# A change to a kernel

A Trainium2 kernel in raw Bass for eight cores. Each change is traced through the code before it is run; then its result is given, and at the end why.

## The inputs

From the reference program:

~~~python
D_MODEL = 2048
BATCH = 4
SEQ = 2048
DEPTH = 1
HEAD_DIM = 128
MEM_LEN = 256
ATT_GROUPS = ((128, 1), (512, 4), (2048, 16))
ATT_HEADS_PER_GROUP = 4
N_ATT_GROUPS = len(ATT_GROUPS)
ATT_WIDTH = N_ATT_GROUPS * ATT_HEADS_PER_GROUP * HEAD_DIM
ATT_OUT_WIDTH = ATT_HEADS_PER_GROUP * HEAD_DIM
ATT_BLOCK = 128
HG_HEADS = 8
HG_KEY = 128
HG_VAL = 128
HG_WIDTH = HG_HEADS * HG_KEY
HG_CHUNK = 64
N_BRANCH = 2
IN_WIDTH = 3 * ATT_WIDTH + 4 * HG_WIDTH + N_BRANCH * D_MODEL
CROSS_HEADS = 4
CROSS_WIDTH = CROSS_HEADS * HEAD_DIM
D_FF = int(math.ceil(8 * D_MODEL / 3 / 256) * 256)
RMS_EPS = 1e-6
kernel_name = "hybrid_dilated_attn_hgrn2_gated_block"
def setup_inputs(seed: int = 0) -> dict:
    key = jax.random.key(seed)
    ks = jax.random.split(key, 20)
    nrm = lambda k, shape, fan_in: jax.random.normal(k, shape, jnp.float32) * (fan_in ** -0.5)
    gain = lambda k, shape: 1.0 + 0.02 * jax.random.normal(k, shape, jnp.float32)
    return {
        "x": jax.random.normal(ks[0], (BATCH, SEQ, D_MODEL), jnp.float32),
        "mem": jax.random.normal(ks[1], (BATCH, MEM_LEN, D_MODEL), jnp.float32),
        "ln_mix_w": gain(ks[2], (DEPTH, D_MODEL)),
        "w_in": nrm(ks[3], (DEPTH, D_MODEL, IN_WIDTH), D_MODEL),
        "hg_norm_w": gain(ks[4], (DEPTH, HG_VAL)),
        "hg_lower_bounds": 0.1 * jax.random.normal(ks[5], (DEPTH + 1, HG_WIDTH), jnp.float32),
        "w_branch_a": nrm(ks[6], (DEPTH, ATT_OUT_WIDTH, D_MODEL), ATT_OUT_WIDTH),
        "w_branch_b": nrm(ks[7], (DEPTH, HG_WIDTH, D_MODEL), HG_WIDTH),
        "w_out": nrm(ks[8], (DEPTH, D_MODEL, D_MODEL), D_MODEL),
        "ln_cross_w": gain(ks[9], (DEPTH, D_MODEL)),
        "ln_mem_w": gain(ks[10], (DEPTH, D_MODEL)),
        "wq_cross": nrm(ks[11], (DEPTH, D_MODEL, CROSS_WIDTH), D_MODEL),
        "wkv_cross": nrm(ks[12], (DEPTH, D_MODEL, 2 * CROSS_WIDTH), D_MODEL),
        "wo_cross": nrm(ks[13], (DEPTH, CROSS_WIDTH, D_MODEL), CROSS_WIDTH),
        "ln_ffn_w": gain(ks[14], (DEPTH, D_MODEL)),
        "w1": nrm(ks[15], (DEPTH, D_MODEL, D_FF), D_MODEL),
        "w3": nrm(ks[16], (DEPTH, D_MODEL, D_FF), D_MODEL),
        "w2": nrm(ks[17], (DEPTH, D_FF, D_MODEL), D_FF),
        "ln_final_w": gain(ks[18], (D_MODEL,)),
    }
~~~

## The kernel

This version passes the check below. Parts that the changes do not touch are left out, as marked.

~~~python
import numpy as np
from contextlib import ExitStack
import concourse.bass as bass
import concourse.mybir as mybir
from concourse.bass_utils import run_bass_kernel_spmd
F32 = mybir.dt.float32
BF16 = mybir.dt.bfloat16
AF = mybir.ActivationFunctionType
ALU = mybir.AluOpType
ENGS = ("pe", "act", "dve", "pool", "sp")
D = 2048
T = 1024
EPS = 1e-6
NW = 7
SCALE = 128.0 ** -0.5
class Op:
    __slots__ = ("eng", "fn", "dma", "idx", "eidx", "deps", "seq", "dsem", "dval", "has_dep")
    def __init__(self, eng, fn, dma):
        self.eng = eng
        self.fn = fn
        self.dma = dma
# ... lines 22 to 34 left out
class Prog:
# ... lines 36 to 42 left out
    def op(self, eng, fn, reads=(), writes=(), dma=False):
        reads = flat(reads)
        writes = flat(writes)
# ... lines 46 to 50 left out
        o.idx = len(self.ops)
# ... lines 52 to 83 left out
    def pe(self, fn, reads=(), writes=()):
        return self.op("pe", fn, reads, writes)
    def act(self, fn, reads=(), writes=()):
        return self.op("act", fn, reads, writes)
    def dve(self, fn, reads=(), writes=()):
        return self.op("dve", fn, reads, writes)
    def pool(self, fn, reads=(), writes=()):
        return self.op("pool", fn, reads, writes)
    def dma(self, q, fn, reads=(), writes=()):
        return self.op(q, fn, reads, writes, dma=True)
    def emit(self, stack):
# ... lines 95 to 121 left out
        def run(ename, eng):
            waited_e = {e: 0 for e in ENGS}
            waited_d = [0] * self.N_DMA_SEMS
            for o in by_eng[ename]:
# ... lines 126 to 134 left out
                for e, v in need_e.items():
                    if v > waited_e[e]:
                        eng.wait_ge(esem[e], v)
                        waited_e[e] = v
                for d, v in need_d.items():
                    if v > waited_d[d]:
                        eng.wait_ge(dsems[d], v)
# ... lines 142 to 147 left out
            if ename == "sp":
                for d in range(self.N_DMA_SEMS):
                    if dtot[d] > waited_d[d]:
                        eng.wait_ge(dsems[d], dtot[d])
# ... lines 152 to 156 left out
def sl(start, n, step=1):
    return slice(start, start + (n - 1) * step + 1, step)
def build():
    nc = bass.Bass("TRN2", target_bir_lowering=False)
    def din(name, shape):
        return nc.dram_tensor(name, shape, F32, kind="ExternalInput").ap()
    xo = din("xo", [T, D])
    xp = din("xp", [T, D])
    memb = din("memb", [256, D])
# ... lines 166 to 169 left out
    w_bb = din("w_bb", [1024, D])
    w_out = din("w_out", [D, D])
    wq_c = din("wq_c", [D, 512])
    wkv_c = din("wkv_c", [D, 1024])
    wo_c = din("wo_c", [512, D])
    w1 = din("w1", [D, 5632])
# ... lines 176 to 184 stand in the diff
    w_in_v = kview(w_in)
    with ExitStack() as st:
        P = Prog(nc)
        def sb(name, shape, dt):
            return st.enter_context(nc.sbuf_tensor(name, shape, dt))
        def ps(name, shape, dt):
            return st.enter_context(nc.psum_tensor(name, shape, dt))
        hT = sb("hT", [128, 2, 16, 1024], BF16)
# ... lines 193 to 200 stand in the diff
        dummy = sb("dummyk", [128, 8], F32)
        rsv = sb("rsv", [128, 32], F32)
        tmp4 = sb("tmp4", [128, 2048], F32)
        tmpf = [tmp4[:, i * 512:(i + 1) * 512] for i in range(4)]
        hgnw = sb("hgnw", [128, 1], F32)
        hgl = sb("hgl", [128, 16], F32)
        epsc = sb("epsc", [128, 1], F32)
        hgc = sb("hgc", [128, 24], F32)
        hdl = [sb("hdl%d" % i, [128, 16], F32) for i in range(2)]
# ... lines 210 to 233 stand in the diff
        P.dve(lambda e: e.tensor_tensor(out=hgl[:, 0:8], in0=hgl[:, 8:16], in1=hgl[:, 0:8], op=ALU.subtract),
              reads=["hgl"], writes=["hgl"])
        P.act(lambda e: e.activation(out=hgl[:, 0:8], in_=hgl[:, 0:8], func=AF.Exp), reads=["hgl"], writes=["hgl"])
        P.dve(lambda e: e.tensor_scalar(out=hgl[:, 0:8], in0=hgl[:, 0:8], scalar1=1.0, scalar2=None, op0=ALU.add),
              reads=["hgl"], writes=["hgl"])
        P.dve(lambda e: e.reciprocal(out=hgl[:, 0:8], in_=hgl[:, 0:8]), reads=["hgl"], writes=["hgl"])
# ... lines 240 to 252 left out
        def wload(src, a, b):
            k = wslot()
            dst = wbuf[k][:, 0:a * b].rearrange("p (a b) -> p a b", a=a)
            wdma(k, dst, src)
            return dst, ("w", k)
        pre = {}
        def prefetch(name, fn):
            if name not in pre:
                pre[name] = fn()
        def take(name, fn):
            if name not in pre:
                pre[name] = fn()
            return pre.pop(name)
        def mm(out, lhsT, rhs, start, stop, reads, writes, skip=False):
            P.pe(lambda e: e.matmul(out, lhsT, rhs, start=start, stop=stop, skip_group_check=skip), reads=reads, writes=writes)
        evc = [0]
        def evac(out, in_, reads, writes, eng=None):
            if eng is None:
                eng = "act" if evc[0] % 2 == 0 else "dve"
                evc[0] += 1
            if eng == "act":
                P.act(lambda e: e.copy(out=out, in_=in_), reads=reads, writes=writes)
            elif eng == "dve":
# ... lines 276 to 324 stand in the diff
            half = w0 // 1024
            c0 = w0 % 1024
# ... lines 327 to 391 stand in the diff
            qcol = g * 512 + hh * 128
            kcol = 1536 + g * 512 + hh * 128
            vcol = 3072 + g * 512 + hh * 128
            wdma(k, qk[:, :, 0, :], w_in_v[:, :, qcol:qcol + 128])
            wdma(k, qk[:, :, 1, :], w_in_v[:, :, kcol:kcol + 128])
            wv_, wvk = wload(w_in_v[:, :, vcol:vcol + 128], 16, 128)
            return qk, ("w", k), wv_, wvk
        HG_COL = {"f": 5632, "i": 6656, "q": 4608, "g": 7680}
        def hg_load(hp, nm):
            c0 = HG_COL[nm] + hp * 256
            return wload(w_in_v[:, :, c0:c0 + 256], 16, 256)
        def mg_load(cp):
# ... lines 404 to 407 left out
            wdma(k, wa, kview(w_ba)[:, :, cp * 256:(cp + 1) * 256])
            wdma(k, wb, kview(w_bb)[:, :, cp * 256:(cp + 1) * 256])
# ... lines 410 to 566 stand in the diff
            hgd[0] += 1
            return i
        BA, BT, BKV = 3, 4, (5, 6)
        BOS = (7, 2)
        TT = PB[BT][:, :].bitcast(BF16)
        def slot(u):
# ... lines 573 to 590 left out
        def hg_key(u):
# ... lines 592 to 594 left out
                t = {"A": F(0, 1), "B": F(2, 3), "K": F(4, 5), "kl": G(0, 1), "klT": G(2, 3), "v": G(4, 5)}
            else:
# ... lines 597 to 603 stand in the diff
            d = slot(u)
            s = d["s"]
            K = hg_key(u)
            (fw, fk), (iw, ik), (qw, qk_), (gw, gk) = W
            c1 = hgc[:, 8 + h:9 + h]
            def proj(w, wk, half, th, dst, key, fn, scale, span=0):
                b = hbank()
                hk = hkeys(half * 1024 + th * 512, half * 1024 + th * 512 + 512)
                for kc in range(16):
                    mm(PB[b][:, :], w[:, kc, j * 128:(j + 1) * 128], hT[:, half, kc, th * 512:(th + 1) * 512],
                       kc == 0, kc == 15, [wk] + hk, [("ps", b)])
                    if kc % 4 == 3 and kc < 15:
                        yield 4 * MM512
                P.act(lambda e: e.activation(out=dst, in_=PB[b][:, :], func=fn, scale=scale),
                      reads=[("ps", b), "Rfree2"], writes=[K(key)])
                yield 4 * MM512
            def vproj(half, t0, n):
                for g in range(n // 4):
# ... lines 622 to 631 left out
                    dst = d["v"][:, g * 512:(g + 1) * 512]
# ... lines 633 to 646 left out
        def hg_ew(u):
# ... lines 648 to 650 left out
            K = hg_key(u)
            c0, c1, nc1 = hgc[:, h:h + 1], hgc[:, 8 + h:9 + h], hgc[:, 16 + h:17 + h]
# ... lines 653 to 681 left out
        def hg_ew2(u):
            h, kind = divmod(u, 3)
            d = slot(u)
            K = hg_key(u)
# ... lines 686 to 699 left out
        def hg_side(u):
# ... lines 701 to 703 left out
            K = hg_key(u)
# ... lines 705 to 719 left out
                P.dve(lambda e: e.tensor_copy(out=U[:], in_=PB[BA][:, 0:128]), reads=[("ps", BA)], writes=[uk])
# ... lines 721 to 728 left out
            for i in range(4):
                P.pe(lambda e, i=i: e.transpose(out=TT[:, i * 128:(i + 1) * 128], in_=d["ke"][:, i * 128:(i + 1) * 128],
                                                identity=ident), reads=[K("ke"), "cb"], writes=[("ps", BT)])
# ... lines 732 to 738 left out
            for c in range(8):
                i, r0 = c // 2, (c % 2) * 64
# ... lines 741 to 745 left out
                P.dve(lambda e, c=c: e.tensor_scalar(out=d["T"][:, c, :], in0=U[:], scalar1=gv[:, c:c + 1], scalar2=None,
                                                     op0=ALU.mult), reads=[uk, ("hgv", u % 2)], writes=[K("T")])
# ... lines 748 to 763 left out
        def hg_rms(u):
# ... lines 765 to 769 left out
            K = hg_key(u)
            BO = BOS[u % 2]
            P.act(lambda e: e.activation(out=d["r"], in_=tmpf[u % 2][:, :], func=AF.Ln, scale=1.0 / 128, bias=epsc[:, 0:1]),
                  reads=[("tmpf", u % 2), "epsc"], writes=[K("r")])
            P.act(lambda e: e.activation(out=d["r"], in_=d["r"], func=AF.Exp, scale=-0.5), reads=[K("r")], writes=[K("r")])
            P.dve(lambda e: e.scalar_tensor_tensor(out=d["on"], in0=PB[BO][:, :], scalar=hgnw[:, 0:1], in1=d["r"],
                                                   op0=ALU.mult, op1=ALU.mult),
# ... lines 777 to 792 stand in the diff
        Wp = None
        for u in range(NU):
            h, kind = divmod(u, 3)
            hp = h // 2
            if u % 6 == 0:
                Wp = [take(("hg", hp, nm), lambda nm=nm: hg_load(hp, nm)) for nm in ("f", "i", "q", "g")]
                if hp < 3:
                    for nm in ("f", "i", "q"):
# ... lines 801 to 807 stand in the diff
        XOLD = {0: [("hgf", i) for i in range(4)], 1: [("hgf", 4), ("hgf", 5)] + HB(0), 2: HB(0) + HB(1), 3: HB(1) + HB(2),
                4: HB(2), 5: [("oh", h, th) for h in range(4) for th in range(2)],
                6: [("oh", h, th) for h in range(4, 8) for th in range(2)], 7: ["o_attT"]}
        def x_load(t):
            P.dma("sp", lambda e: e.dma_start(out=xs[:, t, :], in_=xo[t * 128:(t + 1) * 128, :]),
                  writes=[("x", t, i) for i in range(4)] + XOLD[t])
        def load_row(i):
            k = wslot()
            dst = wbuf[k][:, :].bitcast(F32)
            P.dma("sp", lambda e: e.dma_start(out=dst, in_=lnw[i:i + 1, :].broadcast_to([128, D])), writes=[("w", k)])
            return dst, ("w", k)
# ... lines 819 to 832 stand in the diff
            tsl = slice(th * 512, (th + 1) * 512)
            hk = hkeys(1024 + th * 512, 1024 + (th + 1) * 512)
            for i, (gw, gk) in enumerate(((ga, gak), (gb, gbk))):
                b = nbank()
                for kc in range(16):
                    mm(PB[b][:, :], gw[:, kc, (c % 2) * 128:(c % 2 + 1) * 128], hT[:, 1, kc, tsl], kc == 0, kc == 15,
# ... lines 839 to 863 left out
        for cp in range(8):
            W = take(("mg", cp), lambda: mg_load(cp))
# ... lines 866 to 913 left out
        def scale_x(t, out, row, rk, wkeys, c0=0, n=D):
# ... lines 915 to 1104 left out
        for (fb, W, j) in ((0, W0, 0), (0, W0, 1), (1, W1, 0), (1, W1, 1)):
            ffn_up(fb, W, j, 1)
        use_banks(0, 1, 2, 3, 4, 5, 6, 7)
        for fp in range(NFB // 2 - 2):
            for fb in (2 * fp + 2, 2 * fp + 3):
                W = ffn_load(fb)
# ... lines 1111 to 1118 left out
        for fb in (NFB - 2, NFB - 1):
            W = ffn_load(fb)
# ... lines 1121 to 1141 left out
                store(t - 1, 1024, 1024)
        rstd_x(7)
        for i in range(4):
# ... lines 1145 to 1168 stand in the diff
    x = np.asarray(inputs["x"], np.float32)
    mem = np.asarray(inputs["mem"], np.float32)
# ... lines 1171 to 1177 stand in the diff
        "hg_nw": np.ascontiguousarray(inputs["hg_norm_w"], np.float32).reshape(128, 1),
        "w_ba": np.ascontiguousarray(inputs["w_branch_a"][0], np.float32),
        "w_bb": np.ascontiguousarray(inputs["w_branch_b"][0], np.float32),
        "w_out": np.ascontiguousarray(inputs["w_out"][0], np.float32),
        "wq_c": np.ascontiguousarray(inputs["wq_cross"][0], np.float32),
        "wkv_c": np.ascontiguousarray(inputs["wkv_cross"][0], np.float32),
        "wo_c": np.ascontiguousarray(inputs["wo_cross"][0], np.float32),
        "w1": np.ascontiguousarray(inputs["w1"][0], np.float32),
# ... lines 1186 to 1207 stand in the diff
def kernel(**inputs):
    if "nc" not in _NC_CACHE:
# ... lines 1210 to 1212 left out
    res = run_bass_kernel_spmd(nc, in_maps, core_ids=list(range(8)))
# ... lines 1214 to 1218 left out
~~~

## The check

Each version is built for the chip and then run in the instruction-level simulator with its race detector on. The run must end, and the outputs must be finite and agree with the reference within bounds. A version can fail by a data race, a semaphore race, a deadlock, NaN or inf, wrong values, a read of memory that it has not written, or a refusal by the build. The simulator fills memory that was never written with NaN and refuses most reads of bytes that still belong to an earlier tile. The race detector takes semaphore waits and drains, with what follows from them, as order. Queue order serves between TensorE's matmuls and transposes, except in the row-tile case below; on another engine it does not order a compute instruction's write after an earlier compute instruction's read, whatever the distance. It also counts as data races, when nothing orders them, two engines on one PSUM bank and 32-partition quadrant, reads included; two matmuls from different row tiles of one tiling mode into one bank and quadrant; and two Pool instructions in which different Q7 cores both read or both write the same 16 partitions, the cores being counted from each operand's start partition. A wait on an engine's compute instruction covers its earlier compute instructions. Most reads of SBUF or PSUM bytes last written under another tensor's name are refused, padding included.

## Change 1, to the kernel above

~~~diff
--- before.py
+++ after.py
@@ -176,9 +176,8 @@
     w3 = din("w3", [D, 5632])
     w2 = din("w2", [5632, D])
     lnw = din("lnw", [5, D])
-    pmk = din("pmk", [128, 2])
     cst = din("cst", [128, 1024])
-    cstb = din("cstb", [128, 1024])
+    cstb = din("cstb", [128, 1152])
     y = nc.dram_tensor("y", [T, D], F32, kind="ExternalOutput").ap()
     def kview(w):
         return w.rearrange("(kc p) n -> p kc n", p=128)
@@ -193,8 +192,7 @@
         R = sb("R", [128, 16384], F32)
         wbuf = [sb("wb%d" % i, [128, 4096], BF16) for i in range(NW)]
         cf = sb("cf", [128, 1024], F32)
-        cb = sb("cb", [128, 1024], BF16)
-        pm = sb("pm", [128, 2], F32)
+        cb = sb("cb", [128, 1152], BF16)
         kcT = sb("kcT", [128, 4, 256], BF16)
         vc = sb("vc", [128, 2, 512], BF16)
         ssv = sb("ssv", [128, 32], F32)
@@ -210,24 +208,19 @@
         hgv = [sb("hgv%d" % i, [128, 8], F32) for i in range(2)]
         hU = [sb("hU%d" % i, [128, 128], F32) for i in range(2)]
         PB = [ps("P%d" % i, [128, 512], F32) for i in range(8)]
-        TBk = [PB[6][:, :].bitcast(BF16), PB[7][:, 0:256].bitcast(BF16)]
-        CSB = PB[7][:, 256:512]
         Hprev = hT[:, 0].rearrange("p a b -> p (a b)")
         xs = R[:].rearrange("p (t d) -> p t d", t=8)
         def Rb(a, b):
             return R[:, a:b].bitcast(BF16)
         P.dma("sp", lambda e: e.dma_start(out=cf[:], in_=cst), writes=["cf"])
-        P.dma("sp", lambda e: e.dma_start(out=pm[:], in_=pmk), writes=["pm"])
         P.dma("pool", lambda e: e.dma_start(out=cb[:], in_=cstb), writes=["cb"])
         scm = cf[:, 0:512]
         onesf = cf[:, 512:1024]
         ident = cb[:, 0:128]
-        M01 = cb[:, 128:384]
-        M2 = cb[:, 384:448]
-        MBLK = cb[:, 448:576]
-        ones = cb[:, 576:704]
-        MP2 = cb[:, 704:832]
-        MO2 = cb[:, 832:960]
+        MBLK = cb[:, 128:256]
+        ones = cb[:, 256:384]
+        MSK = cb[:, 384:896]
+        MSK2 = cb[:, 896:1152]
         P.dma("sp", lambda e: e.dma_start(out=hgnw[:], in_=hg_nw), writes=["hgnw"])
         P.dve(lambda e: e.memset(epsc[:], EPS), writes=["epsc"])
         P.dma("sp", lambda e: e.dma_start(out=hgl[:], in_=hg_lb), writes=["hgl"])
@@ -276,49 +269,6 @@
                 P.dve(lambda e: e.tensor_copy(out=out, in_=in_), reads=reads, writes=writes)
             else:
                 P.pool(lambda e: e.tensor_copy(out=out, in_=in_), reads=reads, writes=writes)
-        pbc = [0]
-        npb = [5]
-        def pbank():
-            i = pbc[0] % npb[0]
-            pbc[0] += 1
-            if npb[0] == 7 and i >= 5:
-                i += 1
-            return i
-        tbc = [0]
-        def norm_tile(src, src_key, lnwb, hn, junk, idx, dst_fn, dst_keys, out_f32=None):
-            P.act(lambda e: e.activation(out=junk, in_=src, func=AF.Square, accum_out=ssv[:, idx:idx + 1]),
-                  reads=[src_key], writes=["junk", ("ss", idx)])
-            P.dve(lambda e: e.tensor_scalar(out=rsv[:, idx:idx + 1], in0=ssv[:, idx:idx + 1], scalar1=1.0 / D, scalar2=EPS,
-                                            op0=ALU.mult, op1=ALU.add),
-                  reads=[("ss", idx)], writes=[("rs", idx)])
-            P.act(lambda e: e.activation(out=rsv[:, idx:idx + 1], in_=rsv[:, idx:idx + 1], func=AF.Sqrt),
-                  reads=[("rs", idx)], writes=[("rs", idx)])
-            P.dve(lambda e: e.reciprocal(out=rsv[:, idx:idx + 1], in_=rsv[:, idx:idx + 1]),
-                  reads=[("rs", idx)], writes=[("rs", idx)])
-            if out_f32 is not None:
-                out_ap, out_key = out_f32
-                P.dve(lambda e: e.scalar_tensor_tensor(out=out_ap, in0=src, scalar=rsv[:, idx:idx + 1], in1=lnwb,
-                                                       op0=ALU.mult, op1=ALU.mult),
-                      reads=[src_key, ("rs", idx), "lnwb"], writes=[out_key])
-                return
-            hn_ap, hn_key = hn
-            P.dve(lambda e: e.scalar_tensor_tensor(out=hn_ap, in0=src, scalar=rsv[:, idx:idx + 1], in1=lnwb,
-                                                   op0=ALU.mult, op1=ALU.mult),
-                  reads=[src_key, ("rs", idx), "lnwb"], writes=[hn_key])
-            for r4 in range(4):
-                slot = tbc[0] % 2
-                tbc[0] += 1
-                for j in range(4):
-                    kc = r4 * 4 + j
-                    o_ap = TBk[slot][:, j * 128:(j + 1) * 128]
-                    i_ap = hn_ap[:, kc * 128:(kc + 1) * 128]
-                    P.pe(lambda e, o_ap=o_ap, i_ap=i_ap: e.transpose(out=o_ap, in_=i_ap, identity=ident),
-                         reads=[hn_key, "cb"], writes=[("ps", 6 + slot)])
-                evac(dst_fn(r4 * 4), TBk[slot][:, 0:512].rearrange("p (a b) -> p a b", a=4),
-                     reads=[("ps", 6 + slot)], writes=dst_keys)
-        def load_lnw(i, lnwb):
-            P.dma("sp", lambda e: e.dma_start(out=lnwb, in_=lnw[i:i + 1, :].broadcast_to([128, D])),
-                  writes=["lnwb"])
         def hkeys(w0, w1_):
             return [("h", t) for t in range(w0 // 128, (w1_ - 1) // 128 + 1)]
         def hw(kc, w0, n, step=1):
@@ -327,65 +277,77 @@
             if step == 1:
                 return hT[:, half, kc, c0:c0 + n]
             return hT[:, half, kc, sl(c0, n, step)]
-        xst = [R[:, 0:2048], R[:, 2048:4096]]
-        hnA = [(Rb(4096, 5120), "hn0"), (Rb(5120, 6144), "hn1")]
-        junkA = Rb(6144, 7168)
-        lnwbA = R[:, 8192:10240]
-        mnT = Rb(10240, 12288).rearrange("p (a b) -> p a b", a=16)
-        load_lnw(2, lnwbA)
-        for mt in range(2):
-            s = mt % 2
-            P.dma("sp", lambda e, s=s, mt=mt: e.dma_start(out=xst[s], in_=memb[mt * 128:(mt + 1) * 128, :]),
-                  writes=[("xst", s)])
-            norm_tile(xst[s], ("xst", s), lnwbA, hnA[s], junkA, mt,
-                      lambda kc0, mt=mt: mnT[:, kc0:kc0 + 4, mt * 128:(mt + 1) * 128], ["mnT"])
+        o_attT = Rb(14336, 16384).rearrange("p (h n) -> p h n", h=4)
+        acc = R[:, 12288:14336].rearrange("p (a n) -> p a n", a=2)
+        mnT = Rb(14336, 16384).rearrange("p (a b) -> p a b", a=16)
+        row0 = R[:, 3584:5632]
+        xst = [R[:, 8192:10240], R[:, 10240:12288], R[:, 12288:14336], R[:, 14336:16384]]
+        XK = [("xst", 0), ("xst", 1), "acc", "o_attT"]
+        hnA = [(Rb(2560, 3584), ["hn0"]), (tmp4[:, 1024:2048].bitcast(BF16), [("tmpf", 2), ("tmpf", 3)])]
+        XT = [8, 9, 10, 11, 12, 13, 14, 15, 7, 6, 5, 4, 3, 2, 1, 0, 16, 17]
+        XS = [0, 1, 2, 3, 0, 1, 2, 3, 0, 1, 0, 1, 0, 1, 0, 1, 0, 1]
+        def row_load(i):
+            P.dma("sp", lambda e: e.dma_start(out=row0, in_=lnw[i:i + 1, :].broadcast_to([128, D])), writes=["row0"])
+        def xin(i):
+            t = XT[i]
+            src = xp[t * 128:(t + 1) * 128, :] if t < 8 else (
+                xo[(t - 8) * 128:(t - 7) * 128, :] if t < 16 else memb[(t - 16) * 128:(t - 15) * 128, :])
+            P.dma("sp", lambda e: e.dma_start(out=xst[XS[i]], in_=src), writes=[XK[XS[i]]])
+        def xnorm(i):
+            k = XK[XS[i]]
+            xi = xst[XS[i]]
+            hn, hk = hnA[i % 2]
+            c = rsv[:, i:i + 1]
+            P.act(lambda e: e.activation(out=hn, in_=xi, func=AF.Square, accum_out=c), reads=[k], writes=hk + [("rs", i)])
+            P.act(lambda e: e.activation(out=c, in_=c, func=AF.Ln, scale=1.0 / D, bias=epsc[:, 0:1]),
+                  reads=[("rs", i), "epsc"], writes=[("rs", i)])
+            P.act(lambda e: e.activation(out=c, in_=c, func=AF.Exp, scale=-0.5), reads=[("rs", i)], writes=[("rs", i)])
+            P.dve(lambda e: e.scalar_tensor_tensor(out=hn, in0=xi, scalar=c, in1=row0, op0=ALU.mult, op1=ALU.mult),
+                  reads=[k, ("rs", i), "row0"], writes=hk)
+        def xtr(i):
+            t = XT[i]
+            hn, hk = hnA[i % 2]
+            for g in range(2):
+                b = 4 + g
+                tb = PB[b][:, :].bitcast(BF16)
+                for j in range(8):
+                    kc = g * 8 + j
+                    P.pe(lambda e, tb=tb, j=j, kc=kc: e.transpose(out=tb[:, j * 128:(j + 1) * 128],
+                                                                  in_=hn[:, kc * 128:(kc + 1) * 128], identity=ident),
+                         reads=hk + ["cb"], writes=[("ps", b)])
+                if t < 16:
+                    dst, dk = hT[:, t // 8, g * 8:(g + 1) * 8, (t % 8) * 128:(t % 8 + 1) * 128], ("h", t)
+                else:
+                    dst, dk = mnT[:, g * 8:(g + 1) * 8, (t - 16) * 128:(t - 15) * 128], "o_attT"
+                evac(dst, tb.rearrange("p (a b) -> p a b", a=8), [("ps", b)], [dk], eng=("act", "dve")[g])
+        banks = [[0, 1], 0]
+        def use_banks(*b):
+            banks[0] = list(b)
+            banks[1] = 0
+        def nbank():
+            b = banks[0][banks[1] % len(banks[0])]
+            banks[1] += 1
+            return b
+        MM512 = 0.22
         wkv_v = kview(wkv_c)
-        npb[0] = 7
-        for hh2 in range(2):
-            wk, wkk = wload(wkv_v[:, :, hh2 * 256:(hh2 + 1) * 256], 16, 256)
-            for j in range(2):
-                hh = hh2 * 2 + j
-                b = pbank()
+        def kv_dense(W):
+            for hh in range(4):
+                w, wk = W[hh // 2]
+                b = nbank()
                 for kc in range(16):
-                    mm(PB[b][:, 0:256], wk[:, kc, j * 128:(j + 1) * 128], mnT[:, kc, :], kc == 0, kc == 15,
-                       [wkk, "mnT"], [("ps", b)])
+                    mm(PB[b][:, 0:256], w[:, kc, (hh % 2) * 128:(hh % 2 + 1) * 128], mnT[:, kc, :], kc == 0, kc == 15,
+                       [wk, "o_attT"], [("ps", b)])
                 evac(kcT[:, hh, :], PB[b][:, 0:256], [("ps", b)], ["kcT"])
-        for vb in range(2):
-            wv_, wvk = wload(wkv_v[:, :, 512 + vb * 256:512 + (vb + 1) * 256], 16, 256)
-            for mt in range(2):
-                b = pbank()
-                for kc in range(16):
-                    mm(PB[b][:, 0:256], mnT[:, kc, mt * 128:(mt + 1) * 128], wv_[:, kc, :], kc == 0, kc == 15,
-                       [wvk, "mnT"], [("ps", b)])
-                evac(vc[:, mt, vb * 256:(vb + 1) * 256], PB[b][:, 0:256], [("ps", b)], ["vc"])
-        npb[0] = 5
-        load_lnw(0, lnwbA)
-        for wt in range(16):
-            s = wt % 2
-            src = xp if wt < 8 else xo
-            r0 = (wt % 8) * 128
-            P.dma("sp", lambda e, s=s, src=src, r0=r0: e.dma_start(out=xst[s], in_=src[r0:r0 + 128, :]),
-                  writes=[("xst", s)])
-            norm_tile(xst[s], ("xst", s), lnwbA, hnA[s], junkA, wt,
-                      lambda kc0, wt=wt: hT[:, wt // 8, kc0:kc0 + 4, (wt % 8) * 128:(wt % 8 + 1) * 128],
-                      [("h", wt)])
-        qT = Rb(0, 1536).rearrange("p (g n) -> p g n", g=3)
-        kT = Rb(1536, 3904)
-        Vh = Rb(3904, 6272).rearrange("p (t d) -> p t d", d=128)
-        acc_n = R[:, 6272:7296]
-        acc_d = R[:, 7296:8320]
-        o_attT = Rb(14336, 16384).rearrange("p (h n) -> p h n", h=4)
-        Ebuf = [Rb(10368, 11904), Rb(11904, 13440)]
-        A1KEYS = [("xst", 0), ("xst", 1), "hn0", "hn1", "junk", "lnwb", "mnT"]
-        P.dve(lambda e: e.memset(dummy[:, 0:1], 0.0), writes=A1KEYS + ["Rfree"])
-        KOFF = {0: 0, 1: 1152, 2: 2688}
-        PG = {0: 128, 1: 512, 2: 1024}
-        VOFF = {0: 0, 1: 9, 2: 21}
-        NUMB = [0, 1]
-        DENB = [2, 3]
-        SCB = [4, 5, 6, 7]
-        ec = [0]
-        scc = [0]
+                yield 8 * MM512
+            for vb in range(2):
+                w, wk = W[2 + vb]
+                for mt in range(2):
+                    b = nbank()
+                    for kc in range(16):
+                        mm(PB[b][:, 0:256], mnT[:, kc, mt * 128:(mt + 1) * 128], w[:, kc, :], kc == 0, kc == 15,
+                           [wk, "o_attT"], [("ps", b)])
+                    evac(vc[:, mt, vb * 256:(vb + 1) * 256], PB[b][:, 0:256], [("ps", b)], ["vc"])
+                    yield 8 * MM512
         def att_load(hh, g):
             k = wslot()
             qk = wbuf[k][:, :].rearrange("p (kc t c) -> p kc t c", kc=16, t=2)
@@ -410,157 +372,221 @@
             ga, gak = wload(w_in_v[:, :, 8704 + cp * 256:8704 + (cp + 1) * 256], 16, 256)
             gb, gbk = wload(w_in_v[:, :, 10752 + cp * 256:10752 + (cp + 1) * 256], 16, 256)
             return wa, wb, ("w", k), ga, gak, gb, gbk
-        def att_proj(hh, g):
-            qk, kq, wv_, wvk = take(("att", hh, g), lambda: att_load(hh, g))
-            if g < 2:
-                prefetch(("att", hh, g + 1), lambda: att_load(hh, g + 1))
-            elif hh < 3:
-                prefetch(("att", hh + 1, 0), lambda: att_load(hh + 1, 0))
+        AB = (0, 5632)
+        def abuf(u):
+            o = AB[u % 2]
+            return Rb(o, o + 512), Rb(o + 512, o + 1536), Rb(o + 1536, o + 2560).rearrange("p (t d) -> p t d", d=128)
+        def akey(u, n):
+            return ("at" + n, u % 2)
+        def att_dense(u, W):
+            hh, g = divmod(u, 3)
+            qk, kq, wv_, wvk = W
+            q, k, V = abuf(u)
+            rr = (1, 4, 8)[g]
+            def proj(t, w0, dst, key):
+                b = nbank()
+                n = min(512, 2048 - w0) if g > 0 or w0 >= 1024 else 128
+                for kc in range(16):
+                    mm(PB[b][:, 0:n], qk[:, kc, t, :], hw(kc, w0, n), kc == 0, kc == 15, [kq] + hkeys(w0, w0 + n), [("ps", b)])
+                    if kc % 4 == 3 and kc < 15:
+                        yield 4 * MM512 * n / 512
+                if rr == 1:
+                    evac(dst, PB[b][:, 0:n], [("ps", b), "Rfree2"], [key])
+                else:
+                    evac(dst, PB[b][:, :].rearrange("p (m r) -> p r m", r=rr), [("ps", b), "Rfree2"], [key])
+                yield 4 * MM512 * n / 512
+            def kdst(w0):
+                if g == 0:
+                    c0 = w0 - 896
+                    return k[:, c0:c0 + (512 if w0 >= 1024 else 128)]
+                if g == 1:
+                    n = (w0 - 512) // 512
+                    return k[:, n * 512:(n + 1) * 512].rearrange("p (r m) -> p r m", r=4)
+                half, sg = divmod(w0 // 512, 2)
+                return k[:, half * 1024:(half + 1) * 1024].rearrange("p (r m) -> p r m", r=8)[:, :, sg * 64:(sg + 1) * 64]
+            def vtiles(i0, lst):
+                b = nbank()
+                for i, (w0, step) in enumerate(lst):
+                    hi = min(w0 + 128 * step, (w0 // 1024 + 1) * 1024)
+                    for kc in range(16):
+                        mm(PB[b][:, i * 128:(i + 1) * 128], hw(kc, w0, 128, step), wv_[:, kc, :], kc == 0, kc == 15,
+                           [wvk] + hkeys(w0, hi), [("ps", b)])
+                    if i < len(lst) - 1:
+                        yield 4 * MM512
+                n = len(lst)
+                evac(V[:, i0:i0 + n, :], PB[b][:, 0:n * 128].rearrange("p (a b) -> p a b", a=n), [("ps", b), "Rfree2"],
+                     [akey(u, "V")])
+                yield 4 * MM512
+            for th in range(2):
+                w0 = 1024 + th * 512
+                qd = q[:, th * 512:(th + 1) * 512] if rr == 1 else \
+                    q.rearrange("p (r m) -> p r m", r=rr)[:, :, th * (512 // rr):(th + 1) * (512 // rr)]
+                yield from proj(0, w0, qd, akey(u, "q"))
+                yield from proj(1, w0, kdst(w0), akey(u, "k"))
+                if g == 0:
+                    yield from vtiles(1 + 4 * th, [(1024 + 128 * (4 * th + i), 1) for i in range(4)])
+                elif g == 1:
+                    yield from vtiles(4 + 4 * th, [(1024 + 512 * th + r, 4) for r in range(4)])
+            if g == 2:
+                for th in range(2):
+                    yield from vtiles(8 + 4 * th, [(1024 + 4 * th + r, 8) for r in range(4)])
+            if g == 0:
+                yield from proj(1, 896, kdst(896), akey(u, "k"))
+                yield from vtiles(0, [(896, 1)])
+            elif g == 1:
+                yield from proj(1, 512, kdst(512), akey(u, "k"))
+                yield from vtiles(0, [(512 + r, 4) for r in range(4)])
+            else:
+                for th in range(2):
+                    yield from proj(1, th * 512, kdst(th * 512), akey(u, "k"))
+                for th in range(2):
+                    yield from vtiles(4 * th, [(4 * th + r, 8) for r in range(4)])
+        def blocks(g, b):
+            if g == 0:
+                return [(2 * b, 2 * b), (2 * b + 1, 2 * b), (2 * b + 1, 2 * b + 1), (2 * b + 2, 2 * b + 1)]
+            if g == 1:
+                return [(b, 2 * b), (4 + b, 2 * b), (4 + b, 2 * b + 1), (8 + b, 2 * b + 1)]
+            return [(2 * b, 2 * b), (8 + 2 * b, 2 * b), (2 * b + 1, 2 * b + 1), (8 + 2 * b + 1, 2 * b + 1)]
+        def att_side(u):
+            hh, g = divmod(u, 3)
+            q, k, V = abuf(u)
+            qk_, kk_, vk_ = akey(u, "q"), akey(u, "k"), akey(u, "V")
+            def score(b):
+                sb_ = 2 + b % 2
+                E = tmp4[:, b * 256:(b + 1) * 256].bitcast(BF16)
+                ek = ("E", b)
+                for i, (kt, qb) in enumerate(blocks(g, b)):
+                    mm(PB[sb_][:, i * 128:(i + 1) * 128], k[:, kt * 128:(kt + 1) * 128], q[:, qb * 128:(qb + 1) * 128],
+                       True, True, [kk_, qk_], [("ps", sb_)])
+                P.act(lambda e: e.activation(out=E, in_=PB[sb_][:, :], func=AF.Exp, scale=SCALE), reads=[("ps", sb_)], writes=[ek])
+                if g == 2:
+                    E2 = E.rearrange("p (a n) -> p a n", a=2)
+                    M = MSK2.rearrange("p (a n) -> p a n", a=1).broadcast_to([128, 2, 256])
+                elif g == 1 or b == 0:
+                    E2, M = E, MSK
+                else:
+                    E2 = E.rearrange("p (a n) -> p a n", a=2)
+                    M = MSK[:, 256:512].rearrange("p (a n) -> p a n", a=1).broadcast_to([128, 2, 256])
+                P.dve(lambda e: e.tensor_tensor(out=E2, in0=E2, in1=M, op=ALU.mult), reads=[ek, "cb"], writes=[ek])
+            def pv(b):
+                pb_ = 6 + b % 2
+                E = tmp4[:, b * 256:(b + 1) * 256].bitcast(BF16)
+                ek = ("E", b)
+                bl = blocks(g, b)
+                for j in range(2):
+                    for i in range(2):
+                        mm(PB[pb_][:, j * 128:(j + 1) * 128], V[:, bl[2 * j + i][0], :], E[:, (2 * j + i) * 128:(2 * j + i + 1) * 128],
+                           i == 0, i == 1, [vk_, ek], [("ps", pb_)])
+                E4 = E.rearrange("p (j i n) -> p i j n", j=2, i=2)
+                for i in range(2):
+                    mm(PB[pb_][:, 256:512].rearrange("p (a n) -> p a n", a=2), ones, E4[:, i], i == 0, i == 1, ["cb", ek], [("ps", pb_)])
+                sv = PB[pb_][:, :].rearrange("p (a n) -> p a n", a=2)
+                if g == 0:
+                    dst = acc[:, :, b * 256:(b + 1) * 256]
+                    P.dve(lambda e: e.tensor_copy(out=dst, in_=sv), reads=[("ps", pb_)], writes=["acc"])
+                    return
+                if g == 1:
+                    dst = acc.rearrange("p a (m r) -> p a r m", r=4)[:, :, b, :]
+                else:
+                    dst = acc.rearrange("p a (m r) -> p a r m", r=8)[:, :, 2 * b:2 * b + 2, :]
+                    sv = PB[pb_][:, :].rearrange("p (a r m) -> p a r m", a=2, r=2)
+                P.dve(lambda e: e.tensor_tensor(out=dst, in0=dst, in1=sv, op=ALU.add), reads=[("ps", pb_), "acc"], writes=["acc"])
+            score(0)
+            yield
+            score(1)
+            yield
+            pv(0)
+            score(2)
+            yield
+            pv(1)
+            score(3)
+            yield
+            pv(2)
+            yield
+            pv(3)
+            if g == 2:
+                P.act(lambda e: e.activation(out=acc[:, 1, :], in_=acc[:, 1, :], func=AF.Ln), reads=["acc"], writes=["acc"])
+                P.act(lambda e: e.activation(out=acc[:, 1, :], in_=acc[:, 1, :], func=AF.Exp, scale=-1.0), reads=["acc"],
+                      writes=["acc"])
+                P.dve(lambda e: e.tensor_tensor(out=o_attT[:, hh, :], in0=acc[:, 0, :], in1=acc[:, 1, :], op=ALU.mult),
+                      reads=["acc"], writes=["o_attT"])
+            yield
+        def weave(dense, side, at):
+            acc_ = 0.0
+            ev = sorted([(t, 0, side) for t in at], key=lambda x: x[0]) if not isinstance(side, list) else sorted(side, key=lambda x: x[0])
+            n = 0
+            for c in dense:
+                acc_ += c
+                while n < len(ev) and acc_ >= ev[n][0]:
+                    next(ev[n][2], None)
+                    n += 1
+            while n < len(ev):
+                next(ev[n][2], None)
+                n += 1
+            if not isinstance(side, list):
+                for _ in side:
+                    pass
+        def steps(fns):
+            for f in fns:
+                f()
+                yield
+        row_load(0)
+        for i in range(4):
+            xin(i)
+        W = att_load(0, 0)
+        for i in range(4):
+            xnorm(i)
+            if i > 0:
+                xtr(i - 1)
+            if i + 4 < 9:
+                xin(i + 4)
+        use_banks(0, 1, 6, 7)
+        def nstep(i):
+            def f():
+                if i + 1 < 18:
+                    if XT[i + 1] == 16:
+                        row_load(2)
+                    xnorm(i + 1)
+                xtr(i)
+                j = i + 5 if i + 5 < 9 else i + 3
+                if j < 18 and (i + 5 < 9 or j >= 9):
+                    xin(j)
+            return f
+        NST = {0: [(0.0, 3), (2.5, 4), (5.0, 5), (7.5, 6), (10.0, 7), (15.0, 8)],
+               1: [(1.0, 9), (5.0, 10), (9.0, 11), (13.0, 12), (17.0, 13)], 2: [(1.0, 14), (6.0, 15), (13.0, 16), (20.0, 17)]}
+        ATT_D = (22.5, 28.2, 35.2)
+        prev = None
+        kvW = []
+        for u in range(12):
+            hh, g = divmod(u, 3)
+            if u > 0:
+                W = take(("att", u), lambda: att_load(*divmod(u, 3)))
+            if u < 11:
+                prefetch(("att", u + 1), lambda: att_load(*divmod(u + 1, 3)))
             else:
                 for nm in ("f", "i", "q"):
                     prefetch(("hg", 0, nm), lambda nm=nm: hg_load(0, nm))
-            for th in range(2):
-                b = pbank()
-                for kc in range(16):
-                    mm(PB[b][:, :], qk[:, kc, 0, :], hT[:, 1, kc, th * 512:(th + 1) * 512], kc == 0, kc == 15,
-                       [kq] + hkeys(1024 + th * 512, 1024 + (th + 1) * 512), [("ps", b)])
-                evac(qT[:, g, th * 512:(th + 1) * 512], PB[b][:, :], [("ps", b), "Rfree"], [("qT", g)])
-            segs = []
-            w0 = 1024 - PG[g]
-            while w0 < 2048:
-                n = min(512, (1024 if w0 < 1024 else 2048) - w0)
-                segs.append((w0, n))
-                w0 += n
-            for (w0, n) in segs:
-                b = pbank()
-                for kc in range(16):
-                    mm(PB[b][:, 0:n], qk[:, kc, 1, :], hw(kc, w0, n), kc == 0, kc == 15,
-                       [kq] + hkeys(w0, w0 + n), [("ps", b)])
-                c0 = KOFF[g] + w0 - (1024 - PG[g])
-                evac(kT[:, c0:c0 + n], PB[b][:, 0:n], [("ps", b), "Rfree"], [("kT", g)])
-            tiles = []
-            if g == 0:
-                for n in range(9):
-                    tiles.append((VOFF[0] + n, 896 + 128 * n, 1))
-            elif g == 1:
-                for r in range(4):
-                    for n in range(3):
-                        tiles.append((VOFF[1] + r * 3 + n, 512 + r + 512 * n, 4))
-            else:
-                for r in range(8):
-                    for half in range(2):
-                        tiles.append((VOFF[2] + r * 2 + half, half * 1024 + r, 8))
-            for (ti, w0, step) in tiles:
-                b = pbank()
-                for kc in range(16):
-                    mm(PB[b][:, 0:128], hw(kc, w0, 128, step), wv_[:, kc, :], kc == 0, kc == 15,
-                       [wvk] + hkeys(w0, min(w0 + 128 * step, (w0 // 1024 + 1) * 1024)), [("ps", b)])
-                evac(Vh[:, ti, :], PB[b][:, 0:128], [("ps", b), "Rfree"], [("V", g)])
-        def att_unit(hh, g, mode):
-            ei = (hh * 3 + g) % 2
-            Ef = Ebuf[ei]
-            if g < 2:
-                E = Ef.rearrange("p (t c) -> p t c", c=256)
-            else:
-                E = Ef[:, 0:2048].rearrange("p (t c) -> p t c", c=128)
-            ek = ("E", ei)
-            def score(ti_e, kcols, qcols, ncol, ecol0, mask, bias):
-                if mode != "score":
-                    return
-                sb_ = SCB[scc[0] % 4]
-                scc[0] += 1
-                mm(PB[sb_][:, 0:ncol], kcols, qcols, True, True, [("kT", g), ("qT", g)], [("ps", sb_)])
-                e_ap = E[:, ti_e, ecol0:ecol0 + ncol]
-                if bias is None:
-                    P.act(lambda e: e.activation(out=e_ap, in_=PB[sb_][:, 0:ncol], func=AF.Exp, scale=SCALE),
-                          reads=[("ps", sb_), "Rfree"], writes=[ek])
-                else:
-                    P.act(lambda e: e.activation(out=e_ap, in_=PB[sb_][:, 0:ncol], func=AF.Exp, scale=SCALE,
-                                                 bias=bias),
-                          reads=[("ps", sb_), "pm", "Rfree"], writes=[ek])
-                P.pool(lambda e: e.tensor_tensor(out=e_ap, in0=e_ap, in1=mask, op=ALU.mult),
-                       reads=[ek, "cb"], writes=[ek])
-            def pv(col0, ncol, pairs):
-                if mode != "pv":
-                    return
-                bn = NUMB[col0 // 512]
-                bd = DENB[col0 // 512]
-                c = col0 % 512
-                for i, (vt, e_ap) in enumerate(pairs):
-                    mm(PB[bn][:, c:c + ncol], Vh[:, vt, :], e_ap, i == 0, i == len(pairs) - 1,
-                       [("V", g), ek], [("ps", bn)])
-                for i, (vt, e_ap) in enumerate(pairs):
-                    mm(PB[bd][:, c:c + ncol], ones, e_ap, i == 0, i == len(pairs) - 1,
-                       [ek, "cb"], [("ps", bd)])
-            if g == 0:
-                for n in range(9):
-                    kcols = kT[:, KOFF[0] + 128 * n:KOFF[0] + 128 * (n + 1)]
-                    if n == 0:
-                        score(n, kcols, qT[:, 0, 0:128], 128, 128, M01[:, 128:256], pm[:, 0:1])
-                    elif n == 8:
-                        score(n, kcols, qT[:, 0, 896:1024], 128, 0, M01[:, 0:128], None)
-                    else:
-                        score(n, kcols, qT[:, 0, 128 * (n - 1):128 * (n + 1)], 256, 0, M01, None)
-                for qb in range(8):
-                    pv(qb * 128, 128, [(VOFF[0] + qb, E[:, qb, 128:256]), (VOFF[0] + qb + 1, E[:, qb + 1, 0:128])])
-            elif g == 1:
-                for r in range(4):
-                    for n in range(3):
-                        kcols = kT[:, sl(KOFF[1] + r + 512 * n, 128, 4)]
-                        ti_e = r * 3 + n
-                        if n == 0:
-                            score(ti_e, kcols, qT[:, 1, sl(r, 128, 4)], 128, 128, M01[:, 128:256], pm[:, 0:1])
-                        elif n == 1:
-                            score(ti_e, kcols, qT[:, 1, sl(r, 256, 4)], 256, 0, M01, None)
-                        else:
-                            score(ti_e, kcols, qT[:, 1, sl(r + 512, 128, 4)], 128, 0, M01[:, 0:128], None)
-                for r in range(4):
-                    for qb in range(2):
-                        pv((r * 2 + qb) * 128, 128,
-                           [(VOFF[1] + r * 3 + qb, E[:, r * 3 + qb, 128:256]),
-                            (VOFF[1] + r * 3 + qb + 1, E[:, r * 3 + qb + 1, 0:128])])
-            else:
-                for r in range(8):
-                    for half in range(2):
-                        kcols = kT[:, sl(KOFF[2] + half * 1024 + r, 128, 8)]
-                        score(r * 2 + half, kcols, qT[:, 2, sl(r, 128, 8)], 128, 0, MP2 if half == 0 else MO2,
-                              pm[:, 0:1] if half == 0 else None)
-                for r in range(8):
-                    pv(r * 128, 128, [(VOFF[2] + r * 2, E[:, r * 2, 0:128]), (VOFF[2] + r * 2 + 1, E[:, r * 2 + 1, 0:128])])
-            if mode == "pv":
-                for (banks, acc, akey) in ((NUMB, acc_n, "acc_n"), (DENB, acc_d, "acc_d")):
-                    for bi in range(2):
-                        pb_ = PB[banks[bi]]
-                        if g == 0:
-                            dst = acc[:, bi * 512:(bi + 1) * 512]
-                            P.dve(lambda e, dst=dst, pb_=pb_: e.tensor_copy(out=dst, in_=pb_[:, :]),
-                                  reads=[("ps", banks[bi]), "Rfree"], writes=[akey])
-                        else:
-                            rr = 4 if g == 1 else 8
-                            per = rr // 2
-                            dst = acc.rearrange("p (m r) -> p r m", r=rr)[:, bi * per:(bi + 1) * per, :]
-                            srcv = pb_[:, :].rearrange("p (r m) -> p r m", r=per)
-                            P.dve(lambda e, dst=dst, srcv=srcv: e.tensor_tensor(out=dst, in0=dst, in1=srcv, op=ALU.add),
-                                  reads=[("ps", banks[bi]), akey], writes=[akey])
-        def att_fin(hh):
-            P.dve(lambda e: e.reciprocal(out=acc_d, in_=acc_d), reads=["acc_d"], writes=["acc_d"])
-            P.dve(lambda e, hh=hh: e.tensor_tensor(out=o_attT[:, hh, :], in0=acc_n, in1=acc_d, op=ALU.mult),
-                  reads=["acc_n", "acc_d", "Rfree"], writes=["o_attT"])
-        att_proj(0, 0)
-        for u in range(12):
-            hh, g = divmod(u, 3)
-            att_unit(hh, g, "score")
-            if u + 1 < 12:
-                att_proj(*divmod(u + 1, 3))
-            att_unit(hh, g, "pv")
-            if g == 2:
-                att_fin(hh)
+            ev = []
+            if u in NST:
+                ns = steps([nstep(i) for _, i in NST[u]])
+                ev += [(t, 0, ns) for t, _ in NST[u]]
+            if prev is not None:
+                use_banks(0, 1)
+                D_ = ATT_D[g]
+                ev += [(D_ * f, 1, prev) for f in (0.06, 0.2, 0.36, 0.52, 0.68, 0.84)]
+            if u == 0:
+                pass
+            weave(att_dense(u, W), ev, None)
+            if u == 2:
+                KW = [wload(wkv_v[:, :, i * 256:(i + 1) * 256], 16, 256) for i in range(4)]
+                for _ in kv_dense(KW):
+                    pass
+            prev = att_side(u)
         o_hgT = Rb(10240, 14336).rearrange("p (h n) -> p h n", h=8)
         BSZ = 2304
         BB0 = 3072
-        ATT_KEYS = [("qT", g) for g in range(3)] + [("kT", g) for g in range(3)] + [("V", g) for g in range(3)] + \
-                   ["acc_n", "acc_d", ("E", 0), ("E", 1)]
-        P.dve(lambda e: e.memset(dummy[:, 1:2], 0.0), writes=ATT_KEYS + ["Rfree2"])
+        P.dve(lambda e: e.memset(dummy[:, 1:2], 0.0),
+              writes=[("atq", 0), ("atk", 0), ("atV", 0), "hn0", "row0", "Rfree2"])
         hgd = [0]
         def hbank():
             i = hgd[0] % 2
@@ -597,7 +623,6 @@
                 t = {"A": F(u % 3 - 1), "B": F(2), "C": F(3), "K": F(4), "QS": F(5), "GS": G(0, 1), "qe": G(2), "ke": G(3),
                      "keT": G(4), "v": G(5), "aT": G(6), "T": G(7, 8), "r": G(2, 3), "on": G(7, 8)}
             return lambda n: t[n]
-        MM512 = 0.22
         def hg_dense(u, W):
             h, kind = divmod(u, 3)
             j = h % 2
@@ -777,16 +802,7 @@
                   reads=[("ps", BO), K("r"), "hgnw"], writes=[K("on")])
             P.pool(lambda e: e.tensor_tensor(out=o_hgT[:, h, th * 512:(th + 1) * 512], in0=d["on"], in1=d["GS"], op=ALU.mult),
                    reads=[K("on"), K("GS"), "Rfree2"], writes=[("oh", h, th)])
-        def weave(dense, side, at):
-            acc = 0.0
-            n = 0
-            for c in dense:
-                acc += c
-                while n < len(at) and acc >= at[n]:
-                    next(side, None)
-                    n += 1
-            for _ in side:
-                pass
+        att_prev = prev
         prev = iter(())
         NU = 24
         HG_AT = {0: (5.0, 6.6, 12.0, 13.4), 1: (3.0, 4.5, 6.0), 2: (5.0, 6.6, 12.0, 13.4)}
@@ -801,7 +817,13 @@
                         prefetch(("hg", hp + 1, nm), lambda nm=nm: hg_load(hp + 1, nm))
                 else:
                     prefetch(("mg", 0), lambda: mg_load(0))
-            weave(hg_dense(u, Wp), prev, HG_AT[u % 3])
+            if u == 0:
+                weave(hg_dense(u, Wp), att_prev, (0.5, 1.3, 2.6, 3.5, 6.1, 7.9))
+                P.dve(lambda e: e.memset(dummy[:, 2:3], 0.0),
+                      writes=[("atq", 1), ("atk", 1), ("atV", 1), "acc", ("xst", 0), ("xst", 1), "Rfree2"] +
+                      [("E", b) for b in range(4)] + [("tmpf", i) for i in range(4)])
+            else:
+                weave(hg_dense(u, Wp), prev, HG_AT[u % 3])
             prev = hg_side(u)
         hg_rms(NU - 2)
         HB = lambda s: [("hgb", s, i) for i in range(9)]
@@ -819,14 +841,6 @@
         w_out_v = kview(w_out)
         def wout_load(nb, kh):
             return wload(w_out_v[:, kh * 8:(kh + 1) * 8, nb * 512:(nb + 1) * 512], 8, 512)
-        banks = [[0, 1], 0]
-        def use_banks(*b):
-            banks[0] = list(b)
-            banks[1] = 0
-        def nbank():
-            b = banks[0][banks[1] % len(banks[0])]
-            banks[1] += 1
-            return b
         def mg_gates(c, th, W):
             wa, wb, kab, ga, gak, gb, gbk = W
             par = th
@@ -1145,24 +1159,24 @@
             store(7, i * 512, 512)
         P.emit(st)
     return nc
-def _const_tables():
+def _const_tables(former):
     c = np.ones((128, 1024), np.float32)
     c[:, 0:512:64] = 0.0
     s = np.arange(128)[:, None]
     cc = np.arange(128)[None, :]
     same = (s // 64) == (cc // 64)
-    b = np.zeros((128, 1024), np.float32)
+    b = np.zeros((128, 1152), np.float32)
     b[:, 0:128] = np.eye(128)
     k = np.arange(128)[:, None]
     q = np.arange(128)[None, :]
-    b[:, 128:256] = (k <= q)
-    b[:, 256:384] = (k >= q)
-    q64 = np.arange(64)[None, :]
-    b[:, 384:448] = (k <= 64 + q64)
-    b[:, 448:576] = (same & (cc >= s))
-    b[:, 576:704] = 1.0
-    b[:, 704:832] = ((k % 2) == (q % 2))
-    b[:, 832:960] = (((k % 2) == (q % 2)) & (k <= q))
+    b[:, 128:256] = (same & (cc >= s))
+    b[:, 256:384] = 1.0
+    b[:, 384:512] = (k >= q) * former
+    b[:, 512:640] = (k <= q)
+    b[:, 640:768] = (k >= q)
+    b[:, 768:896] = (k <= q)
+    b[:, 896:1024] = ((k % 2) == (q % 2)) * former
+    b[:, 1024:1152] = (((k % 2) == (q % 2)) & (k <= q))
     return c, b
 _NC_CACHE = {}
 def _prep_inputs(inputs):
@@ -1171,7 +1185,6 @@
     lnw = np.stack([np.asarray(inputs["ln_mix_w"], np.float32)[0], np.asarray(inputs["ln_cross_w"], np.float32)[0],
                     np.asarray(inputs["ln_mem_w"], np.float32)[0], np.asarray(inputs["ln_ffn_w"], np.float32)[0],
                     np.asarray(inputs["ln_final_w"], np.float32)], axis=0)
-    cst, cstb = _const_tables()
     shared = {
         "w_in": np.ascontiguousarray(inputs["w_in"][0], np.float32),
         "hg_lb": np.ascontiguousarray(np.asarray(inputs["hg_lower_bounds"], np.float32).reshape(2, 8, 128).transpose(2, 0, 1).reshape(128, 16)),
@@ -1186,22 +1199,14 @@
         "w3": np.ascontiguousarray(inputs["w3"][0], np.float32),
         "w2": np.ascontiguousarray(inputs["w2"][0], np.float32),
         "lnw": np.ascontiguousarray(lnw),
-        "cst": cst,
-        "cstb": cstb,
     }
     in_maps = []
     for c in range(8):
         b, h = c // 2, c % 2
         m = dict(shared)
         m["xo"] = np.ascontiguousarray(x[b, h * T:(h + 1) * T])
-        pmk = np.zeros((128, 2), np.float32)
-        if h == 1:
-            m["xp"] = np.ascontiguousarray(x[b, 0:T])
-        else:
-            m["xp"] = np.zeros((T, D), np.float32)
-            pmk[:, 0] = -30000.0
-            pmk[0:64, 1] = -30000.0
-        m["pmk"] = pmk
+        m["xp"] = np.ascontiguousarray(x[b, 0:T]) if h == 1 else np.zeros((T, D), np.float32)
+        m["cst"], m["cstb"] = _const_tables(float(h))
         m["memb"] = np.ascontiguousarray(mem[b])
         in_maps.append(m)
     return in_maps
~~~

### Trace

1. The diff, in order.
 - Inputs: `pmk` goes, `cstb` grows to 1152 columns, and `pm` goes.
 - `cb` becomes [128, 1152] BF16, with new offsets for `MBLK`, `ones`, `MSK`, `MSK2`.
 - `norm_tile`, `load_lnw`, `pbank` and the upfront norm loops go. `row_load`, `xin`, `xnorm`, `xtr` (PSUM banks 4, 5), `use_banks` and `kv_dense` come.
 - New R map: `AB = (0, 5632)`, `hn0` at 2560, `row0` at 3584, `xst` at 8192 to 16384, `acc` at 12288, `o_attT`/`mnT` at 14336.
 - `att_proj`/`att_unit` become generators `att_dense` (banks 0, 1, at first also 6, 7) and `att_side` (scores in 2, 3; PV in 6, 7).
 - `weave` is generalised and moved; the norms of tiles 3 to 17 become events in `NST`.
 - The HGRN loop weaves the last attention side and places a second barrier memset.
 - The host masks now multiply by `former`.

2. Constants. `b` has eye 0:128, `MBLK` 128:256, ones 256:384, four masks 384:896, two masks 896:1152. These match the slices `cb[:, 384:896]` and `cb[:, 896:1152]`. Score block order for g=0, b=0 is (kt 0, qb 0), (1, 0), (1, 1), (2, 1), so masks `k>=q` times former, `k<=q`, `k>=q`, `k<=q` fit. A multiplied zero replaces the old -30000 bias; `xp` is zeros for h=0, so the scores stay finite. This closes.

3. R overlaps. Unit 0 uses words 0:2560 and `hn0` 2560:3584, `row0` 3584:5632, unit 1 5632:8192, `xst[0]` 8192:10240, `xst[1]` 10240:12288. Slot 2 shares words and key with `acc`, and slot 3 shares words and key `o_attT` with `mnT`. `hnA[1]` is tmp4 words 1024:2048, while `E` for b 0..3 takes 0:1024. No overlap goes without a shared key here.

4. Input slots. The preamble runs `xin(0..3)`, then for i = 0..3 `xnorm(i)` and `xin(i + 4)` into the same slot, under the same key. `nstep(3)` runs `xnorm(4)`, `xtr(3)`, then `xin(8)` into slot 0. `nstep(4)` and `nstep(5)` load nothing: j = 7 and 8 fail `j >= 9`. `nstep(6)` loads 9 into slot 1, whose last reader `xnorm(5)` came in `nstep(4)`. `nstep(14)` loads 17, the last. `row_load(2)` is issued in `nstep(15)` after `xnorm(15)`. The slot rotation holds.

5. Is every `hT` tile written before the dense stream reads it? Since the stream is recorded in program order, a matmul recorded before the evacuation of its tile has no writer to depend on. The preamble loop is `xnorm(i)` then `if i > 0: xtr(i - 1)`. At i=3 it does `xnorm(3)` and `xtr(2)`. So before `weave` only `xtr(0)`, `xtr(1)`, `xtr(2)` are recorded: XT gives tiles 8, 9, 10.

6. Tile 11 is XT[3], written only by `xtr(3)`, which stands in `nstep(3)`, the event `(0.0, 3)` of `NST[0]`. `weave` reads:
 `for c in dense:` / `acc_ += c` / `while n < len(ev) and acc_ >= ev[n][0]:`.
 The events are looked at only after the generator has given its first value. No event runs before the loop, time 0.0 included, and the `if u == 0: pass` in front of the call records nothing.

7. What does `att_dense(0, W)` record before its first yield? th=0, w0=1024, `proj(0, 1024, ...)`: n = min(512, 1024) = 512. The loop records kc = 0, 1, 2, 3 with `hw(kc, 1024, 512)`, and yields at `kc % 4 == 3`. Each of the four reads `hT[:, 1, kc, 0:512]`, keys `hkeys(1024, 1536)` = h8 to h11. Columns 384:512 are tile 11, `(t % 8) * 128` = 3 * 128. After that yield acc_ = 0.88 ≥ 0.0, and `nstep(3)` records the transposes and the two evacuations of tile 11.

8. Could something else have filled these columns? `hT` is a fresh `sb` tensor and its only writer in the printed lines up to here is `xtr`'s `evac(dst, ...)`. Old code normalised all 16 tiles before any projection; that block is removed. So four matmuls take 128 columns of never-written bf16 data. The key `("h", 11)` on them can only make the later evacuation wait for the matmuls, the reverse of what is needed. The kc 4 to 15 matmuls come after `nstep(3)` and are sound, but the sum in bank 0 already holds the unwritten columns.

9. Do the later tiles keep their margins? A projection costs 16 * 0.22 = 3.52, so th=0 ends at 10.56 (q, k, four V tiles). Tiles 12 to 15 come at 2.5, 5.0, 7.5, 10.0, before th=1. Tile 7 at 15.0 precedes `proj(1, 896)` at 21.12. For u=1 tiles 6, 5, 4 come by 9.0, well before its window 512 keys; for u=2 tiles 3 to 0 come by 6.0 at the latest, before the former half. `mnT` is complete at 20.0, and `kv_dense` follows the weave. Only tile 11 is late.

10. PSUM. Transposes 4, 5; scores 2, 3; PV 6, 7; dense 0, 1. Unit 0's use of 6 and 7 carries `("ps", b)` keys against the PV of unit 0, woven later. In `pv`, each group starts and stops before the next group's first matmul in that bank; the Trainium skill's PSUM page says a `first_mm` clears only bits, not data, so finished columns survive. This closes.

11. The barriers. The first memset retires buffer 0, `hn0`, `row0`; the second, after unit 11's side, retires buffer 1, `acc`, `xst`, `E`, `tmpf`. How the left-out HGRN lines use them is not printed; nothing printed contradicts it.

12. Weighing: the read of tile 11 before its write is certain on every schedule, because it is fixed by recording order, and it falls in the first projection of the kernel. The unwritten bytes are NaN-filled, so NaN would follow downstream; but the first event is the read of never-written memory. The forecast is that failure.

Verdict before the run: it reads memory that it has not written, or goes out of bounds (chance of passing: 4 in 100).

### Result

The version read memory that it had not written, or went out of bounds.

~~~text
RuntimeError: Attempt to read data for sbuf tensor hT (id: 6) accessed memory that's partially uninitialized
~~~

## Trying a fix

Steps 5 to 8 found this fault. The partially uninitialized `hT` (id: 6) is tile 11, columns 384:512 of the own half: the first four matmuls of `proj(0, 1024, ...)` are recorded before `nstep(3)`, whose `xtr(3)` alone fills it. That step must run before `weave`; a second, likely slip in the weight ring is mended too.

~~~diff
--- before.py
+++ after.py
@@ -553,5 +553,5 @@
                     xin(j)
             return f
-        NST = {0: [(0.0, 3), (2.5, 4), (5.0, 5), (7.5, 6), (10.0, 7), (15.0, 8)],
+        NST = {0: [(2.5, 4), (5.0, 5), (7.5, 6), (10.0, 7), (15.0, 8)],
                1: [(1.0, 9), (5.0, 10), (9.0, 11), (13.0, 12), (17.0, 13)], 2: [(1.0, 14), (6.0, 15), (13.0, 16), (20.0, 17)]}
         ATT_D = (22.5, 28.2, 35.2)
@@ -562,5 +562,7 @@
             if u > 0:
                 W = take(("att", u), lambda: att_load(*divmod(u, 3)))
-            if u < 11:
+            if u == 2:
+                KW = [wload(wkv_v[:, :, i * 256:(i + 1) * 256], 16, 256) for i in range(4)]
+            elif u < 11:
                 prefetch(("att", u + 1), lambda: att_load(*divmod(u + 1, 3)))
             else:
@@ -576,10 +578,10 @@
                 ev += [(D_ * f, 1, prev) for f in (0.06, 0.2, 0.36, 0.52, 0.68, 0.84)]
             if u == 0:
-                pass
+                nstep(3)()
             weave(att_dense(u, W), ev, None)
             if u == 2:
-                KW = [wload(wkv_v[:, :, i * 256:(i + 1) * 256], 16, 256) for i in range(4)]
                 for _ in kv_dense(KW):
                     pass
+                prefetch(("att", u + 1), lambda: att_load(*divmod(u + 1, 3)))
             prev = att_side(u)
         o_hgT = Rb(10240, 14336).rearrange("p (h n) -> p h n", h=8)
~~~

Tiles 8 to 11 are now recorded before any projection; later steps keep their times. `wslot` is likely a ring of `NW = 7`. Formerly att 3 took two slots, `KW` four, and att 4's second load reused att 3's `qk` before unit 3 read it. Now `KW` follows unit 2's two slots, and att 3 loads after `kv_dense`, so no live slot is reused. The left-out HGRN lines remain the main risk of wrong values or a race. Chance of passing: 85 in 100.

The patched version passed the check.

The pass confirms that running `nstep(3)` ahead of `weave` cures the unwritten read; the patched version was not run on a chip. It gives up interleaving that step with unit 0, and loading unit 3's weights before unit 2's dense stream. "must run before `weave`" is too strong: ahead of `for c in dense:` would do. The ring hunks guess at the left-out `wslot`, and no run tested them alone.

## Why change 1 failed

The rule comes from the check, which refuses a read of unwritten memory, and from recording order: a read recorded before its writer cannot depend on it. Before the change, the loop that normalised all 16 tiles ahead of any projection from `hT` protected these lines. A chip would be harmed too, by the code alone (not run): a quarter of the contraction, 4 of 16 kc, would take stale SBUF bytes for 128 query columns.

The trace in hindsight. The forecast was right, by the real cause: steps 5 to 7 decided it.

Two side statements are false. Step 1, "the norms of tiles 3 to 17 become events": `xnorm(3)` is in the preamble, and the events carry norms 4 to 17 and transposes 3 to 17. Step 8, "normalised all 16 tiles before any projection": the old code ran the cross K and V projections first; none read `hT`.

The trace did not count the weight slots. If `wslot` is a plain ring of 7, as is likely, the second load for unit 4 replaced unit 3's `qk` before unit 3 read it. The failing run stopped too early to show this.

Step 11 rests on left-out lines. The patched version's pass gives no sign of a fault in its barriers.

To carry over. When a change interleaves producers into a generator of consumers, check which reads are recorded before the first yield: an event timed 0.0 that is tested only after that yield comes too late for them.
